# A change to a kernel

A Trainium2 kernel in Tile. Each change is traced through the code before it is run; then its result is given, and at the end why.

## The inputs

From the reference program:

~~~python
D_MODEL = 1024
BATCH = 1
SEQ = 1024
DEPTH = 1
D_MIX = D_MODEL
HEAD_DIM = 64
D_ATTN = D_MIX // 2
D_CONV = D_MIX - D_ATTN
N_HEADS = D_ATTN // HEAD_DIM
N_KV_HEADS = 2
GQA_GROUP = N_HEADS // N_KV_HEADS
D_KV = N_KV_HEADS * HEAD_DIM
WINDOW = 128
BLOCK = WINDOW
CONV_WIDTH = 31
N_BUCKETS = 32
MAX_DISTANCE = 128
D_FF = 2816
FFN_CONV_WIDTH = 3
LN_EPS = 1e-5
DEEPNORM_ALPHA = (2.0 * DEPTH) ** 0.25
DEEPNORM_BETA = (8.0 * DEPTH) ** -0.25
Q_END = D_ATTN
K_END = Q_END + D_KV
V_END = K_END + D_KV
A_END = V_END + D_CONV
D_IN = A_END + D_CONV
kernel_name = "hybrid_swa_sink_conformer_convffn_deepnorm"
_first_inputs = setup_inputs
_narrow_inputs = setup_inputs
~~~

The reference program's inputs, by name, type and shape:

~~~text
x: float32 [1, 1024, 1024]
w_in: float32 [1, 1024, 1792]
b_in: float32 [1, 1792]
attn_sinks: float32 [1, 8]
rel_bias_table: float32 [32, 8]
conv_dw_w: float32 [1, 31, 512]
conv_dw_b: float32 [1, 512]
conv_ln_g: float32 [1, 512]
conv_ln_b: float32 [1, 512]
attn_out_gain: float32 [1, 512]
conv_out_gain: float32 [1, 512]
w_out: float32 [1, 1024, 1024]
b_out: float32 [1, 1024]
ln1_g: float32 [1, 1024]
ln1_b: float32 [1, 1024]
w_up: float32 [1, 1024, 5632]
ffn_dw_w: float32 [1, 3, 5632]
ffn_dw_b: float32 [1, 5632]
w_down: float32 [1, 2816, 1024]
ln2_g: float32 [1, 1024]
ln2_b: float32 [1, 1024]
~~~

## The kernel

This version passes the check below.

~~~python
from contextlib import ExitStack
import math
import numpy as np
import concourse.bass as bass
import concourse.tile as tile
from concourse import mybir
from concourse._compat import with_exitstack
F32 = mybir.dt.float32
F32R = mybir.dt.float32r
AF = mybir.ActivationFunctionType
ALU = mybir.AluOpType
P = 128
S = 1024
D = 1024
KT = D // P
NH = 8
HD = 64
DA = 512
W = 128
NB = S // W
HALF = 512
TB = HALF // P
KW = 31
DFF = 2816
NC = DFF // P
NBUCKET = 32
EPS = 1e-5
ALPHA = 2.0 ** 0.25
NEG = -1e30
LINE = 384
GROUP = 2
ALONE = 6
SCRIPT = ('0hx00j0hxixxiiiacaaaaaaaaaaaaannnaaagaggqqgaaaqkqoAAAoAAAAAo'
          'ACAoAAllAANAAAANAlAlfNfAOOOfOffLLLLsffffsss')
SKEW = (1, 2, 5)
KOFF = (4, 5)
AHEAD = 1
LNM = (0, 0, 1, 1)
XM = (1, 1)
PT = {'x0': 'AT', 'x1': 'AS', 'glu0': 'AS', 'glu1': 'A', 'kv0': 'A', 'kv1': 'A', 'q0': 'AN', 'q1': 'A', 'v0': 'T', 'v1': 'T',
      'tail': 'T', 'out0': 'A', 'out1': 'A', 'ln0': 'A', 'ln1': 'A', 'up0': 'AY', 'up1': 'AY', 'down0': 'SNY', 'down1': 'S'}
PS = {'A': 2, 'S': 2, 'T': 2, 'Y': 1, 'N': 1}
UNIT = 512
BASE = 384
D0 = 74
LANES = {
    'raw': [D0, D0 + 2, D0 + 4], 'wh': [D0 + i for i in range(6, 12)], 'wl': [D0 + i for i in range(12, 17)],
    'z': [D0 + i for i in (17, 18, 19)], 'cy': [D0 + i for i in range(20, 28)], 'p': [D0 + i for i in range(28, 32)],
    'hank': [D0 + i for i in range(28, 32)], 'bias': [D0 + i for i in range(32, 36)], 'sq': [D0 + 36],
    'nsum': [8, 9], 'nz': [10], 'nsq': [48, 49, 50, 51], 'ph': [52, 54],
    'bo': [D0 + 20], 'g1': [D0 + 22], 'b1': [D0 + 20],
    'oh': [16, 17, 18, 19, 20, 21], 'ol': [22, 23, 24, 25, 26, 27], 'or': [28, 30],
    'gh': [40, 41, 42, 43], 'gl': [44, 45, 46, 47],
}
LANES_NORM1 = {'nsum': [68, 69], 'nz': [70], 'nsq': [64, 65, 66, 67]}
LANES_OUT1 = {'bo': [32], 'oh': [48, 49, 50, 51, 52], 'ol': [53, 54, 55, 38, 39], 'or': [34, 36]}
LANES_FFN = {'gh': [D0 + i for i in range(28, 32)], 'gl': [D0 + i for i in range(24, 28)]}
LANES_JOINT = {'z': [D0 + i for i in (17, 18, 19, 36)],
               'ts': [D0 + i for i in (32, 33, 34)], 'u': [D0 + i for i in (20, 21, 22, 23, 35)]}
FREE = [i for a in (0, 1, 2, 3, 5) for i in range(8 * a, 8 * a + 8)]
LANES_END = {'g2': [D0 + 32], 'b2': [D0 + 34], 'gh': FREE[0:6], 'gl': FREE[6:12], 'dh': FREE[12:24], 'dl': FREE[24:36]}
@with_exitstack
def hybrid_layer_kernel(
    ctx: ExitStack,
    tc: tile.TileContext,
    x, w_in, b_in, attn_sinks, rel_bias_table, conv_dw_w, conv_dw_b,
    conv_ln_g, conv_ln_b, attn_out_gain, conv_out_gain, w_out, b_out,
    ln1_g, ln1_b, w_up, ffn_dw_w, ffn_dw_b, w_down, ln2_g, ln2_b,
    c_mats, c_line, out,
):
    nc = tc.nc
    ps = ctx.enter_context(tc.tile_pool(name="ps", bufs=4, space=bass.MemoryType.PSUM))
    dr = ctx.enter_context(tc.tile_pool(name="dr", bufs=1, space=bass.MemoryType.DRAM))
    lanes = {k: list(v) for k, v in LANES.items()}
    turn = {}
    placed = {}
    def at(byte, shape, dt=F32, tag="t"):
        key = (byte, tuple(shape), dt)
        if key not in placed:
            placed[key] = nc.alloc_sbuf_tensor_at(f"{tag}_{len(placed)}", list(shape), dt, offset=BASE + byte)[:]
        return placed[key]
    def sbt(shape, tag, dt=F32):
        lane = lanes[tag]
        k = turn.get(tag, 0) % len(lane)
        turn[tag] = k + 1
        return at(lane[k] * 4 * UNIT, shape, dt, tag)
    def psA(shape=(P, 512)):
        return ps.tile(list(shape), F32, name="psA", tag="A", bufs=PS["A"])
    def psB(shape=(P, 512), tag="T"):
        return ps.tile(list(shape), F32, name="ps" + tag, tag=tag, bufs=PS[tag])
    ps_turn = {}
    def psk(key, shape=(P, 512)):
        tags = PT[key]
        k = ps_turn[key] = ps_turn.get(key, -1) + 1
        return psB(shape, tags[k % len(tags)])
    def f(ap):
        return ap.bitcast(F32)
    order = mybir.DependencyInfo(mybir.DependencyClass.NoSync, mybir.DependencyReason.DATA)
    last_load = [None]
    last_bulk = [None]
    def chain(first, last):
        if last_bulk[0] is not None:
            tc.add_manual_dep(first.ins, last_bulk[0].ins.name, order, reason="matrix products keep their order")
        last_bulk[0] = last
    last_tap = [None]
    def tap(i):
        if last_tap[0] is not None:
            tc.add_manual_dep(i.ins, last_tap[0].ins.name, order, reason="one convolution tap at a time")
        last_tap[0] = i
    def load(dst, src):
        i = nc.sync.dma_start(out=dst, in_=src).ins
        if last_load[0] is not None:
            tc.add_manual_dep(i, last_load[0].name, order, reason="loads keep their order")
        last_load[0] = i
    tiny = at(111 * 4 * UNIT, [P, 408], F32, "tiny")
    rings, top = {}, [0]
    def ring(tag, w, n):
        if tag not in rings:
            rings[tag] = [top[0], 0, n]
            top[0] += w * n
        r = rings[tag]
        o = r[0] + r[1] % r[2] * w
        r[1] += 1
        return tiny[:, o:o + w]
    HC = 4 * (KW - 1 + HALF)
    def hconv_area(H):
        return at((56 + 8 * H) * 4 * UNIT, [P, 4, KW - 1 + HALF], F32, "hconv")
    def early(o, n, parts=P):
        return at(56 * 4 * UNIT + 4 * (HC + o), [P, n], F32, "early")[0:parts, :]
    const = at(72 * 4 * UNIT, [P, 8 * P], F32, "const")
    ident = const[:, 0:P]
    nc.scalar.dma_start(out=ident, in_=c_mats[0])
    ones = const[:, P:2 * P]
    nc.vector.memset(ones, 1.0 / 512.0)
    ones1 = const[:, 2 * P:3 * P]
    nc.vector.memset(ones1, 1.0)
    par = const[:, 3 * P:6 * P].rearrange("p (i c) -> p i c", c=P)
    carry = const[:, 6 * P:6 * P + 4 * NC].rearrange("p (u t) -> p u t", t=2)
    small = const[:, 6 * P + 4 * NC:]
    mhalf = small[:, 0:4]
    nc.vector.memset(mhalf, -0.5)
    bq8 = small[:, 4:8]
    sink = small[:, 8:16]
    nsink = small[:, 16:24]
    flip = early(0, P)
    nc.scalar.dma_start(out=flip, in_=c_mats[1])
    def r128(ap):
        return ap.rearrange("(r c) -> r c", c=P)
    pr1 = early(1 * P, P)
    pr2 = early(2 * P, P)
    pr3 = early(3 * P, P)
    nc.vector.memset(pr1, 0.0)
    nc.vector.memset(pr2, 0.0)
    nc.vector.memset(pr3, 0.0)
    def head_rows(dst, src):
        for g in range(2):
            nc.scalar.dma_start(
                out=dst[:, g * HD:(g + 1) * HD],
                in_=src[g * 256:(g + 1) * 256].rearrange("(i d) -> i d", d=HD))
    head_rows(pr1[0:4, :], b_in[0:512])
    nc.scalar.dma_start(out=pr1[4:14, :], in_=r128(b_in[512:1792]))
    nc.scalar.dma_start(out=pr1[14:18, :], in_=r128(conv_dw_b))
    nc.scalar.dma_start(out=pr2[0:124, :], in_=conv_dw_w.rearrange("k (r c) -> (k r) c", c=P))
    nc.scalar.dma_start(out=pr1[18:22, :], in_=r128(conv_ln_g))
    nc.scalar.dma_start(out=pr1[22:26, :], in_=r128(conv_ln_b))
    head_rows(pr1[26:30, :], attn_out_gain)
    nc.scalar.dma_start(out=pr1[30:34, :], in_=r128(conv_out_gain))
    nc.scalar.dma_start(out=pr1[34:78, :], in_=r128(ffn_dw_b))
    nc.scalar.dma_start(out=pr1[78:122, :], in_=r128(ffn_dw_w[2]))
    nc.scalar.dma_start(out=pr3[0:88, :], in_=ffn_dw_w[0:2].rearrange("k (r c) -> (k r) c", c=P))
    def parameters():
        tp = psB()
        for i, pr in enumerate((pr1, pr2, pr3)):
            nc.tensor.transpose(out=tp[:, i * P:(i + 1) * P], in_=pr, identity=ident)
        nc.vector.tensor_copy(out=par, in_=tp[:, 0:3 * P].rearrange("p (i c) -> p i c", c=P))
        nc.vector.tensor_scalar(out=bq8, in0=par[:, 0, 0:4], scalar1=0.125, scalar2=None, op0=ALU.mult)
    def pcol(t, i):
        return par[:, t, i:i + 1]
    bk, bv = pcol(0, 4), pcol(0, 5)
    ba = [pcol(0, 6 + i) for i in range(4)]
    bg = [pcol(0, 10 + i) for i in range(4)]
    cdb = [pcol(0, 14 + i) for i in range(4)]
    clg = [pcol(0, 18 + i) for i in range(4)]
    clb = [pcol(0, 22 + i) for i in range(4)]
    gain = [pcol(0, 26 + i) for i in range(8)]
    fdb = [pcol(0, 34 + i) for i in range(2 * NC)]
    fw = [[pcol(2, i) for i in range(2 * NC)], [pcol(2, 44 + i) for i in range(2 * NC)],
          [pcol(0, 78 + i) for i in range(2 * NC)]]
    def cdw(k, c):
        return pcol(1, k * 4 + c)
    def split_part(part, tags=("wh", "wl")):
        n, m = part.shape[1], part.shape[2]
        h = sbt([P, n, m], tags[0], F32R)
        nc.scalar.copy(out=h, in_=part)
        l = sbt([P, n, m], tags[1], F32R)
        nc.gpsimd.tensor_tensor(out=l, in0=part, in1=f(h), op=ALU.subtract)
        return [h[:, j, :] for j in range(n)], [l[:, j, :] for j in range(n)]
    def split_weights(src_dma, shape=(P, KT, P), tags=("wh", "wl", "raw")):
        raw = sbt(list(shape), tags[2])
        for dst, src in src_dma(raw):
            load(dst, src)
        n = shape[1]
        hs, ls = [], []
        for k in range(2):
            h, l = split_part(raw[:, k * n // 2:(k + 1) * n // 2, :], tags)
            hs += h
            ls += l
        return hs, ls
    def cols(w, c0):
        wv = w.rearrange("(kt p) m -> p kt m", p=P)
        return lambda raw: [(raw, wv[:, :, c0:c0 + P])]
    def qcols(i):
        def g(raw):
            r = []
            for k in range(2):
                c0 = k * 256 + i * HD
                r.append((raw[:, :, k * HD:(k + 1) * HD],
                          w_in.rearrange("(kt p) m -> p kt m", p=P)[:, :, c0:c0 + HD]))
            return r
        return g
    def mm3(o, wh, wl, xh, xl):
        m = []
        for kt in range(KT):
            m.append(nc.tensor.matmul(out=o, lhsT=wh[kt], rhs=xh[kt], start=kt == 0, stop=False))
            m.append(nc.tensor.matmul(out=o, lhsT=wh[kt], rhs=xl[kt], start=False, stop=False))
        for kt in range(KT):
            m.append(nc.tensor.matmul(out=o, lhsT=wl[kt], rhs=xh[kt], start=False, stop=kt == KT - 1))
        chain(m[0], m[-1])
    def transpose_split(src, xh, xl, t, key):
        for q in range(2):
            b = psk(key)
            for k in range(4):
                kt = q * 4 + k
                nc.tensor.transpose(out=b[:, k * P:(k + 1) * P], in_=src[:, kt * P:(kt + 1) * P], identity=ident)
            bv_ = b.rearrange("p (k t) -> p k t", t=P)
            hd = xh[q][:, :, t * P:(t + 1) * P]
            nc.scalar.copy(out=hd, in_=bv_)
            nc.vector.tensor_tensor(out=xl[q][:, :, t * P:(t + 1) * P], in0=bv_, in1=f(hd), op=ALU.subtract)
    def bcast_row(v, tag):
        t = sbt([P, D], tag)
        load(t, v.partition_broadcast(P))
        return t
    def rsqrt_eps(out_, in_, n, tag="rv"):
        v = ring(tag, 4, 4)
        nc.vector.tensor_scalar(out=v[:, 0:n], in0=in_, scalar1=EPS, scalar2=None, op0=ALU.add)
        nc.gpsimd.tensor_tensor(out=out_, in0=v[:, 0:n], in1=mhalf[:, 0:n], op=ALU.pow)
    def row_stats(r):
        st = ring("st", 12, 2).rearrange("p (a b) -> p a b", a=2)
        for i in range(2):
            nc.vector.bn_stats(out=st[:, i, :], in_=r[:, i * 512:(i + 1) * 512])
        mv = ring("mv", 2, 2)
        nc.vector.bn_aggr(out=mv, in_=st.rearrange("p a b -> p (a b)"))
        rstd = ring("rstd", 1, 2)
        rsqrt_eps(rstd, mv[:, 1:2], 1)
        return mv, rstd
    def layer_norm_rows(r, g, b, H):
        mv, rstd = row_stats(r)
        if LNM[H]:
            nc.vector.scalar_tensor_tensor(out=r, in0=r, scalar=mv[:, 0:1], in1=g, op0=ALU.subtract, op1=ALU.mult)
            nc.vector.scalar_tensor_tensor(out=r, in0=r, scalar=rstd, in1=b, op0=ALU.mult, op1=ALU.add)
        else:
            nc.vector.tensor_scalar(out=r, in0=r, scalar1=mv[:, 0:1], scalar2=rstd, op0=ALU.subtract, op1=ALU.mult)
            nc.gpsimd.tensor_tensor(out=r, in0=r, in1=g, op=ALU.mult)
            nc.vector.tensor_tensor(out=r, in0=r, in1=b, op=ALU.add)
    xT = {}
    qT = {}
    vp = {}
    hconv = {}
    yA, yC, sA, sC = {}, {}, {}, {}
    x1T = {}
    acc = {}
    def area(i):
        return at(i * 4 * 4 * UNIT, [P, 4, HALF], F32R, "x")
    def pair(i):
        return area(2 * i), area(2 * i + 1)
    kt_ = at(36 * 4 * UNIT, [P, 2, S], F32R, "kh")
    kh, kl = kt_[:, 0, :], kt_[:, 1, :]
    def load_x(H):
        (h0, l0), (h1, l1) = pair(2 * H), pair(2 * H + 1)
        xT[H] = ((h0, h1), (l0, l1))
        for t in range(TB):
            xr = sbt([P, D], "raw")
            r0 = (H * TB + t) * P
            load(xr, x[r0:r0 + P, :])
            transpose_split(xr, (h0, h1), (l0, l1), t, "x%d" % H)
            yield
    def glu(H, c):
        xh, xl = [[x_[kt // 4][:, kt % 4, :] for kt in range(KT)] for x_ in xT[H]]
        wa = split_weights(cols(w_in, 768 + c * P))
        pa = psk("glu%d" % H)
        mm3(pa, *wa, xh, xl)
        wg = split_weights(cols(w_in, 1280 + c * P))
        pg = psk("glu%d" % H)
        mm3(pg, *wg, xh, xl)
        sg = sbt([P, HALF], "z")
        nc.scalar.activation(out=sg, in_=pg, func=AF.Sigmoid, bias=bg[c], scale=1.0)
        hc = hconv_area(H)[:, c, :]
        hconv[H, c] = hc
        if H == 0:
            nc.vector.memset(hc[:, 0:KW - 1], 0.0)
        else:
            nc.vector.tensor_copy(out=hc[:, 0:KW - 1], in_=hconv[0, c][:, HALF:HALF + KW - 1])
        nc.vector.scalar_tensor_tensor(out=hc[:, KW - 1:], in0=pa, scalar=ba[c], in1=sg, op0=ALU.add, op1=ALU.mult)
    def proj_kv(H):
        xh, xl = [[x_[kt // 4][:, kt % 4, :] for kt in range(KT)] for x_ in xT[H]]
        w = split_weights(cols(w_in, 512))
        p = psk("kv%d" % H)
        mm3(p, *w, xh, xl)
        kf = sbt([P, HALF], "z")
        nc.scalar.activation(out=kf, in_=p, func=AF.Identity, bias=bk, scale=1.0)
        sl = slice(H * HALF, (H + 1) * HALF)
        nc.scalar.copy(out=kh[:, sl], in_=kf)
        nc.gpsimd.tensor_tensor(out=kl[:, sl], in0=kf, in1=f(kh[:, sl]), op=ALU.subtract)
        w = split_weights(cols(w_in, 640))
        p = psk("kv%d" % H)
        mm3(p, *w, xh, xl)
        vf = sbt([P, HALF], "z")
        nc.scalar.activation(out=vf, in_=p, func=AF.Identity, bias=bv, scale=1.0)
        b = psk("v%d" % H)
        for t in range(TB):
            nc.tensor.transpose(out=b[:, t * P:(t + 1) * P], in_=vf[:, t * P:(t + 1) * P], identity=ident)
        vp_ = []
        for t in range(TB):
            v = at(((32 if H == 0 else 48) + t) * 4 * UNIT, [P, 2, 2, P], F32R, "vpad")
            nc.gpsimd.memset(f(v), 0.0)
            for g in range(2):
                cs = slice(g * HD, (g + 1) * HD)
                src = b[:, t * P + g * HD:t * P + (g + 1) * HD]
                nc.scalar.copy(out=v[:, 0, g, cs], in_=src)
                nc.vector.tensor_tensor(out=v[:, 1, g, cs], in0=src, in1=f(v[:, 0, g, cs]), op=ALU.subtract)
            vp_.append(v)
        vp[H] = vp_
    def proj_q(H):
        xh, xl = [[x_[kt // 4][:, kt % 4, :] for kt in range(KT)] for x_ in xT[H]]
        qh, ql = pair(5 if H == 0 else 0)
        qT[H] = (qh, ql)
        for i in range(4):
            w = split_weights(qcols(i))
            p = psk("q%d" % H)
            mm3(p, *w, xh, xl)
            qf = sbt([P, HALF], "z")
            nc.scalar.activation(out=qf, in_=p, func=AF.Identity, bias=bq8[:, i:i + 1], scale=0.125)
            nc.scalar.copy(out=qh[:, i, :], in_=qf)
            nc.gpsimd.tensor_tensor(out=ql[:, i, :], in0=qf, in1=f(qh[:, i, :]), op=ALU.subtract)
            yield
    def conv_pair(H, c0, dst):
        KO = KOFF[H]
        extra = {}
        for i, c in enumerate((c0, c0 + 1)):
            for k in range(KO):
                slot = 2 * i if k == 0 else 1
                prod = at(64 * 4 * UNIT + 4 * (HC + slot * HALF), [P, HALF], F32, "cp")
                nc.scalar.mul(out=prod, in_=hconv[H, c][:, k:k + HALF], mul=cdw(k, c))
                if k == 0:
                    extra[c] = prod
                else:
                    nc.gpsimd.tensor_tensor(out=extra[c], in0=extra[c], in1=prod, op=ALU.add)
        for k in range(KW - 1, KO - 1, -1):
            for c in (c0, c0 + 1):
                src = hconv[H, c][:, k:k + HALF]
                if k == KW - 1:
                    tap(nc.vector.tensor_scalar(out=dst[c], in0=src, scalar1=cdw(k, c), scalar2=cdb[c],
                                                op0=ALU.mult, op1=ALU.add))
                else:
                    tap(nc.vector.scalar_tensor_tensor(out=dst[c], in0=src, scalar=cdw(k, c), in1=dst[c],
                                                       op0=ALU.mult, op1=ALU.add))
            if k % 8 == 0:
                yield
        for c in (c0, c0 + 1):
            nc.gpsimd.tensor_tensor(out=dst[c], in0=dst[c], in1=extra[c], op=ALU.add)
    def conv(H):
        y = [sbt([P, HALF], "cy") for c in range(4)]
        for c0 in (0, 2):
            yield from conv_pair(H, c0, y)
        cyt[H] = y
    def conv_norm(H):
        y = cyt[H]
        mean = psB(tag="N")
        sums = [sbt([P, HALF], "nsum") for _ in range(2)]
        for i in range(2):
            nc.gpsimd.tensor_tensor(out=sums[i], in0=y[2 * i], in1=y[2 * i + 1], op=ALU.add)
        nc.gpsimd.tensor_tensor(out=sums[0], in0=sums[0], in1=sums[1], op=ALU.add)
        nc.tensor.matmul(out=mean, lhsT=ones, rhs=sums[0], start=True, stop=True)
        var = psB((P, 4), "N")
        sqs = []
        for c in range(4):
            nc.vector.tensor_tensor(out=y[c], in0=y[c], in1=mean, op=ALU.subtract)
            sq = sbt([P, HALF], "nsq")
            nc.scalar.square(out=sq, in_=y[c])
            sqs.append(sq)
        yield
        for t in range(TB):
            for c in range(4):
                nc.tensor.matmul(out=var[:, t:t + 1], lhsT=sqs[c][:, t * P:(t + 1) * P], rhs=ones[:, 0:1],
                                 start=c == 0, stop=c == 3)
        rstd = ring("crstd", 4, 2)
        rsqrt_eps(rstd, var, 4, "nrv")
        dg = sbt([P, TB, P], "nz")
        for t in range(TB):
            nc.vector.tensor_scalar(out=dg[:, t, :], in0=ident, scalar1=rstd[:, t:t + 1], scalar2=None, op0=ALU.mult)
        rb = psB(tag="N")
        nc.tensor.matmul(out=rb, lhsT=ones1, rhs=dg, start=True, stop=True)
        yield
        yh, yl = [[a[:, c, :] for c in range(4)] for a in pair(1)]
        sqs = []
        for c in range(4):
            nc.vector.tensor_tensor(out=y[c], in0=y[c], in1=rb, op=ALU.mult)
            nc.scalar.activation(out=y[c], in_=y[c], func=AF.Silu, bias=clb[c], scale=clg[c])
            nc.scalar.mul(out=yh[c], in_=y[c], mul=gain[4 + c])
            nc.vector.scalar_tensor_tensor(out=yl[c], in0=y[c], scalar=gain[4 + c], in1=f(yh[c]),
                                           op0=ALU.mult, op1=ALU.subtract)
            sq = sbt([P, HALF], "nsq")
            nc.scalar.square(out=sq, in_=y[c])
            sqs.append(sq)
        ms = psB((P, 4), "N")
        for t in range(TB):
            for c in range(4):
                nc.tensor.matmul(out=ms[:, t:t + 1], lhsT=sqs[c][:, t * P:(t + 1) * P], rhs=ones[:, 0:1],
                                 start=c == 0, stop=c == 3)
        s = ring("sC", 4, 2)
        rsqrt_eps(s, ms, 4, "nrv")
        yC[H] = (yh, yl)
        sC[H] = s
        yield
    def attn(H):
        bias = bias_t[0]
        s = ring("sA", 4, 2)
        sA[H] = s
        yp, pts, phs, sqs = {}, {}, {}, {}
        units = [(t, g, pr) for t in range(TB) for g in range(2) for pr in range(2)]
        def front(u):
            t, g, pr = u
            b = H * TB + t
            qh, ql = [a[:, :, t * P:(t + 1) * P] for a in qT[H]]
            gs = slice(g * HD, (g + 1) * HD)
            k0 = max(b - 1, 0) * P
            ks = slice(k0, k0 + 2 * P)
            lo = P if b == 0 else 0
            nk = 2 * P - lo
            sc = psB((P, 2, 2 * W), "S")
            pt = sbt([P, 2, 2 * W], "p")
            sm = ring("sm", 8, 6)
            m, nm, es, den = [sm[:, 2 * k:2 * k + 2] for k in range(4)]
            for i in range(2):
                for n, (a, c) in enumerate(((qh, kh), (qh, kl), (ql, kh))):
                    nc.tensor.matmul(out=sc[:, i, :], lhsT=a[gs, 2 * pr + i, :], rhs=c[gs, ks],
                                     start=n == 0, stop=n == 2)
            h0 = g * 4 + pr * 2
            for i in range(2):
                nc.vector.tensor_tensor_reduce(
                    out=pt[:, i, lo:], in0=sc[:, i, 0:nk], in1=bias[h0 // 2][:, i, lo:], op0=ALU.add, op1=ALU.max,
                    scale=1.0, scalar=-3.0e38, accum_out=m[:, i:i + 1])
            hs = slice(h0, h0 + 2)
            nc.vector.scalar_tensor_tensor(out=nm, in0=m, scalar=-1.0, in1=nsink[:, hs], op0=ALU.mult, op1=ALU.min)
            nc.vector.tensor_tensor(out=es, in0=sink[:, hs], in1=nm, op=ALU.add)
            for i in range(2):
                nc.scalar.activation(out=pt[:, i, lo:], in_=pt[:, i, lo:], func=AF.Exp, bias=nm[:, i:i + 1],
                                     scale=1.0, accum_out=den[:, i:i + 1])
            nc.scalar.activation(out=es, in_=es, func=AF.Exp)
            nc.vector.tensor_tensor(out=den, in0=den, in1=es, op=ALU.add)
            nc.vector.reciprocal(out=den, in_=den)
            for i in range(2):
                nc.gpsimd.tensor_scalar(out=pt[:, i, lo:], in0=pt[:, i, lo:], scalar1=den[:, i:i + 1],
                                        scalar2=1.0, op0=ALU.mult, op1=ALU.mult)
            pts[u] = pt
        def mid(u):
            b = H * TB + u[0]
            pt = pts.pop(u)
            tb = psB((P, 2, 2 * P))
            pT = sbt([P, 2, 2, 2 * P], "ph", F32R)
            k0 = 1 if b == 0 else 0
            for kb in range(k0, 2):
                for i in range(2):
                    nc.tensor.transpose(out=tb[:, kb, i * P:(i + 1) * P], in_=pt[:, i, kb * P:(kb + 1) * P],
                                        identity=ident)
            nc.scalar.copy(out=pT[:, 0, k0:2, :], in_=tb[:, k0:2, :])
            nc.vector.tensor_tensor(out=pT[:, 1, k0:2, :], in0=tb[:, k0:2, :], in1=f(pT[:, 0, k0:2, :]),
                                    op=ALU.subtract)
            phs[u] = pT
        def back(u):
            t, g, pr = u
            b = H * TB + t
            if (g, pr) == (0, 0):
                yp[t] = psB(tag="Y")
            pT = phs.pop(u)
            ph, pl = pT[:, 0], pT[:, 1]
            o = yp[t][:, pr * 2 * P:(pr + 1) * 2 * P]
            k0 = 1 if b == 0 else 0
            for kb in range(k0, 2):
                kblk = b - 1 + kb
                vh, vl = [vp[kblk // TB][kblk % TB][:, i, g, :] for i in range(2)]
                first = g == 0 and pr == 0 and kb == k0
                last = g == 1 and pr == 1 and kb == 1
                nc.tensor.matmul(out=o, lhsT=vh, rhs=ph[:, kb, :], start=first, stop=False)
                nc.tensor.matmul(out=o, lhsT=vh, rhs=pl[:, kb, :], start=False, stop=False)
                nc.tensor.matmul(out=o, lhsT=vl, rhs=ph[:, kb, :], start=False, stop=last)
            if (g, pr) == (1, 1):
                yh, yl = [a[:, :, t * P:(t + 1) * P] for a in qT[H]]
                yv = yp[t].rearrange("p (i q) -> p i q", q=P)
                for i in range(4):
                    nc.scalar.mul(out=yh[:, i], in_=yv[:, i], mul=gain[i])
                for i in range(4):
                    nc.vector.scalar_tensor_tensor(out=yl[:, i], in0=yv[:, i], scalar=gain[i], in1=f(yh[:, i]),
                                                   op0=ALU.mult, op1=ALU.subtract)
                sq = sbt([P, HALF], "sq")
                nc.scalar.square(out=sq, in_=yp[t])
                sqs[t] = sq
                yA[b] = (yh, yl)
        def tail(t):
            ms = psk("tail", (P, 4))
            for i in range(4):
                nc.tensor.matmul(out=ms[:, 0:1], lhsT=sqs[t][:, i * P:(i + 1) * P], rhs=ones[:, 0:1],
                                 start=i == 0, stop=i == 3)
            rsqrt_eps(s[:, t:t + 1], ms[:, 0:1], 1)
        n = len(units)
        m0, b0, t0 = SKEW
        for k in range(n + t0):
            if k < n:
                front(units[k])
            if 0 <= k - m0 < n:
                mid(units[k - m0])
            if 0 <= k - b0 < n:
                back(units[k - b0])
            if k >= t0 and (k - t0) % 4 == 3:
                tail((k - t0) // 4)
            yield
    def wout_rows(c0, q0):
        def g(raw):
            r = []
            for j in range(4):
                c = c0 + j
                if c < 4:
                    for k in range(2):
                        rows = slice(k * 256 + c * HD, k * 256 + (c + 1) * HD)
                        r.append((raw[k * HD:(k + 1) * HD, j, :], w_out[rows, q0:q0 + 256]))
            if c0 >= 4:
                r = [(raw, w_out[c0 * P:(c0 + 4) * P, q0:q0 + 256].rearrange("(c p) n -> p c n", p=P))]
            return r
        return g
    def split_wout(c0, q0):
        return split_weights(wout_rows(c0, q0), (P, 4, 256), ("oh", "ol", "or"))
    cyt = {}
    bias_t = {}
    def out_proj(H):
        ych, ycl = yC[H]
        bo = bcast_row(b_out, "bo")
        for t in range(TB):
            b = H * TB + t
            a = at((56 + 2 * b) * 4 * UNIT, [P, D], F32, "acc")
            acc[b] = a
            load(a, x[b * P:(b + 1) * P, :])
            if XM[H]:
                nc.vector.scalar_tensor_tensor(out=a, in0=a, scalar=ALPHA, in1=bo, op0=ALU.mult, op1=ALU.add)
            else:
                nc.scalar.mul(out=a, in_=a, mul=ALPHA)
                nc.gpsimd.tensor_tensor(out=a, in0=a, in1=bo, op=ALU.add)
        for q in range(4):
            wa = split_wout(0, q * 256)
            wc = split_wout(4, q * 256)
            for t in range(TB):
                b = H * TB + t
                cs = slice(q * 256, (q + 1) * 256)
                yah, yal = yA[b]
                ts_ = slice(t * P, (t + 1) * P)
                pa = psk("out%d" % H, (P, 2, 256))
                m = []
                for c in range(4):
                    m.append(nc.tensor.matmul(out=pa[:, 0, :], lhsT=yah[:, c, :], rhs=wa[0][c], start=c == 0, stop=False))
                    m.append(nc.tensor.matmul(out=pa[:, 0, :], lhsT=yah[:, c, :], rhs=wa[1][c], start=False, stop=False))
                    m.append(nc.tensor.matmul(out=pa[:, 0, :], lhsT=yal[:, c, :], rhs=wa[0][c], start=False, stop=c == 3))
                for c in range(4):
                    m.append(nc.tensor.matmul(out=pa[:, 1, :], lhsT=ych[c][:, ts_], rhs=wc[0][c], start=c == 0, stop=False))
                    m.append(nc.tensor.matmul(out=pa[:, 1, :], lhsT=ych[c][:, ts_], rhs=wc[1][c], start=False, stop=False))
                    m.append(nc.tensor.matmul(out=pa[:, 1, :], lhsT=ycl[c][:, ts_], rhs=wc[0][c], start=False, stop=c == 3))
                if H == 0:
                    chain(m[0], m[-1])
                a = acc[b][:, cs]
                nc.vector.scalar_tensor_tensor(out=a, in0=pa[:, 0, :], scalar=sA[H][:, t:t + 1], in1=a,
                                               op0=ALU.mult, op1=ALU.add)
                nc.vector.scalar_tensor_tensor(out=a, in0=pa[:, 1, :], scalar=sC[H][:, t:t + 1], in1=a,
                                               op0=ALU.mult, op1=ALU.add)
            yield
    def ln1(H, g, b):
        (h0, l0), (h1, l1) = [pair(i) for i in ((2, 3) if H == 0 else (4, 6))]
        xh, xl = (h0, h1), (l0, l1)
        x1T[H] = (xh, xl)
        for t in range(TB):
            a = acc[H * TB + t]
            layer_norm_rows(a, g, b, H)
            transpose_split(a, xh, xl, t, "ln%d" % H)
            nc.scalar.mul(out=a, in_=a, mul=ALPHA)
            yield
    def up_branch(H, u):
        xh, xl = [[x_[kt // 4][:, kt % 4, :] for kt in range(KT)] for x_ in x1T[H]]
        w = split_weights(cols(w_up, u * P))
        p = psk("up%d" % H)
        mm3(p, *w, xh, xl)
        z = sbt([P, HALF], "z")
        nc.scalar.activation(out=z, in_=p, func=AF.Identity, bias=fdb[u], scale=fw[2][u])
        if H == 0:
            nc.vector.tensor_copy(out=carry[:, u, :], in_=p[:, HALF - 2:HALF])
        nc.vector.scalar_tensor_tensor(out=z[:, 1:], in0=p[:, 0:HALF - 1], scalar=fw[1][u], in1=z[:, 1:],
                                       op0=ALU.mult, op1=ALU.add)
        nc.vector.scalar_tensor_tensor(out=z[:, 2:], in0=p[:, 0:HALF - 2], scalar=fw[0][u], in1=z[:, 2:],
                                       op0=ALU.mult, op1=ALU.add)
        if H == 1:
            nc.vector.scalar_tensor_tensor(out=z[:, 0:1], in0=carry[:, u, 1:2], scalar=fw[1][u], in1=z[:, 0:1],
                                           op0=ALU.mult, op1=ALU.add)
            nc.vector.scalar_tensor_tensor(out=z[:, 0:2], in0=carry[:, u, :], scalar=fw[0][u], in1=z[:, 0:2],
                                           op0=ALU.mult, op1=ALU.add)
        return z
    def up(H, c):
        zg = up_branch(H, c)
        nc.scalar.activation(out=zg, in_=zg, func=AF.Silu)
        zu = up_branch(H, NC + c)
        nc.vector.tensor_tensor(out=zu, in0=zu, in1=zg, op=ALU.mult)
        gh, gl = sbt([P, HALF], "gh", F32R), sbt([P, HALF], "gl", F32R)
        nc.scalar.copy(out=gh, in_=zu)
        nc.vector.tensor_tensor(out=gl, in0=zu, in1=f(gh), op=ALU.subtract)
        return gh, gl
    def wdown(c, tags=("wh", "wl", "raw")):
        return split_weights(lambda raw: [(raw.rearrange("p k m -> p (k m)"), w_down[c * P:(c + 1) * P, :])],
                             (P, 2, HALF), tags)
    def down(H, gs, ws, after=None):
        for t in range(TB):
            a = acc[H * TB + t]
            tsl = slice(t * P, (t + 1) * P)
            for ch in range(2):
                p = psk("down%d" % H)
                n = len(gs)
                for j in range(n):
                    gh, gl = gs[j]
                    wh, wl = [w[ch] for w in ws[j]]
                    nc.tensor.matmul(out=p, lhsT=gh[:, tsl], rhs=wh, start=j == 0, stop=False)
                    nc.tensor.matmul(out=p, lhsT=gh[:, tsl], rhs=wl, start=False, stop=False)
                    nc.tensor.matmul(out=p, lhsT=gl[:, tsl], rhs=wh, start=False, stop=j == n - 1)
                asl = a[:, ch * 512:(ch + 1) * 512]
                nc.vector.tensor_tensor(out=asl, in0=p, in1=asl, op=ALU.add)
            if after is not None:
                after(t)
    def ffn(H, cs):
        for c0 in range(0, len(cs), GROUP):
            group = cs[c0:c0 + GROUP]
            gs = []
            for c in group:
                gs.append(up(H, c))
                yield
            ws = [wdown(c) for c in group]
            down(H, gs, ws)
            yield
    left = {}
    turns = [0]
    sums = {n: [[a[:, k, :] for k in range(4)] for a in pair(i)] for n, i in ((1, 5), (3, 0), (2, 1), (4, 2))}
    def add(o, *terms):
        (x0, s0), (x1, s1) = terms[0], terms[1]
        nc.vector.tensor_tensor(out=o, in0=x0, in1=x1, op=ALU.add if s1 > 0 else ALU.subtract)
        for x_, s_ in terms[2:]:
            nc.vector.tensor_tensor(out=o, in0=o, in1=x_, op=ALU.add if s_ > 0 else ALU.subtract)
    def keep(n, k, o):
        h, l = [x_[k] for x_ in sums[n]]
        nc.scalar.copy(out=h, in_=o)
        nc.gpsimd.tensor_tensor(out=l, in0=o, in1=f(h), op=ALU.subtract)
    def left_sums():
        a1h, a1l = x1T[1]
        a2h, a2l = x1T[0]
        o = {}
        for k in range(4):
            p1h, p1l, p2h, p2l = [[f(a[i][:, k, :]) for i in range(2)] for a in (a1h, a1l, a2h, a2l)]
            for n in (1, 3, 2):
                o[n] = sbt([P, HALF], "u")
                if n == 1:
                    add(o[n], (p2h[0], 1), (p2h[1], 1), (p2l[0], 1), (p2l[1], 1))
                elif n == 3:
                    add(o[n], (p1h[0], 1), (p2h[0], -1), (p1l[0], 1), (p2l[0], -1))
                else:
                    add(o[n], (o[1], 1), (p1h[0], -1), (p1l[0], -1))
                keep(n, k, o[n])
            yield
    def last_sum():
        a1h, a1l = x1T[1]
        a2h, a2l = x1T[0]
        for k in range(4):
            o = sbt([P, HALF], "u")
            s2h, s2l = [f(x_[k]) for x_ in sums[2]]
            add(o, (f(a1h[1][:, k, :]), 1), (s2h, -1), (f(a1l[1][:, k, :]), 1), (s2l, -1))
            keep(4, k, o)
        def ks(a):
            return [a[:, k, :] for k in range(4)]
        left.update({1: (ks(a1h[0]), ks(a1l[0])), 2: (ks(a1h[1]), ks(a1l[1])), 3: sums[4], 4: (ks(a2h[1]), ks(a2l[1])),
                     5: sums[1], 6: sums[2], 7: sums[3]})
    def product(o, n, w):
        wh, wl = w
        xh, xl = left[n]
        m = []
        for k in range(4):
            m.append(nc.tensor.matmul(out=o, lhsT=wh[k], rhs=xh[k], start=k == 0, stop=False))
            m.append(nc.tensor.matmul(out=o, lhsT=wh[k], rhs=xl[k], start=False, stop=False))
        for k in range(4):
            m.append(nc.tensor.matmul(out=o, lhsT=wl[k], rhs=xh[k], start=False, stop=k == 3))
        chain(m[0], m[-1])
    def conv3(src, u, before):
        z = sbt([P, HALF], "z")
        nc.scalar.activation(out=z, in_=src, func=AF.Identity, bias=fdb[u], scale=fw[2][u])
        nc.vector.scalar_tensor_tensor(out=z[:, 1:], in0=src[:, 0:HALF - 1], scalar=fw[1][u], in1=z[:, 1:],
                                       op0=ALU.mult, op1=ALU.add)
        nc.vector.scalar_tensor_tensor(out=z[:, 2:], in0=src[:, 0:HALF - 2], scalar=fw[0][u], in1=z[:, 2:],
                                       op0=ALU.mult, op1=ALU.add)
        if before is not None:
            nc.vector.scalar_tensor_tensor(out=z[:, 0:1], in0=before[:, 1:2], scalar=fw[1][u], in1=z[:, 0:1],
                                           op0=ALU.mult, op1=ALU.add)
            nc.vector.scalar_tensor_tensor(out=z[:, 0:2], in0=before, scalar=fw[0][u], in1=z[:, 0:2],
                                           op0=ALU.mult, op1=ALU.add)
        return z
    def gated(zg, zu):
        nc.scalar.activation(out=zg, in_=zg, func=AF.Silu)
        nc.vector.tensor_tensor(out=zu, in0=zu, in1=zg, op=ALU.mult)
        gh, gl = sbt([P, HALF], "gh", F32R), sbt([P, HALF], "gl", F32R)
        nc.scalar.copy(out=gh, in_=zu)
        nc.vector.tensor_tensor(out=gl, in0=zu, in1=f(gh), op=ALU.subtract)
        return gh, gl
    def joint_up(c):
        raws = []
        for u in (c, NC + c):
            raw = sbt([P, KT, P], "raw")
            for dst, src in cols(w_up, u * P)(raw):
                load(dst, src)
            raws.append(raw)
        (b11, b21), (b12, b22) = [(r[:, 0:4, :], r[:, 4:8, :]) for r in raws]
        def tsum(x0, x1):
            t = sbt([P, 4, P], "ts")
            nc.vector.tensor_tensor(out=t, in0=x0, in1=x1, op=ALU.subtract)
            return t
        def prod(n, b):
            o = (psA, psB)[turns[0] % 2]()
            turns[0] += 1
            product(o, n, split_part(b))
            return o
        def usum(o, x0, x1):
            nc.vector.tensor_tensor(out=o, in0=x0, in1=x1, op=ALU.add)
        c11, c12, c21, c22 = [sbt([P, HALF], "u") for _ in range(4)]
        p1 = prod(1, b11)
        nc.scalar.copy(out=c11, in_=p1)
        t1 = tsum(b12, b11)
        t2 = tsum(b22, t1)
        p6 = prod(6, t2)
        usum(c12, p6, c11)
        t3 = tsum(b22, b12)
        p7 = prod(7, t3)
        usum(c21, p7, c12)
        p2 = prod(2, b21)
        usum(c11, p2, c11)
        zg1 = conv3(c11, c, None)
        p5 = prod(5, t1)
        usum(c22, p5, c21)
        zu0 = conv3(c22, NC + c, None)
        usum(c12, p5, c12)
        t4 = tsum(b21, t2)
        p4 = prod(4, t4)
        usum(c21, p4, c21)
        zg0 = conv3(c21, c, None)
        halo(zg1, c21, c)
        p3 = prod(3, b22)
        usum(c12, p3, c12)
        zu1 = conv3(c12, NC + c, c22[:, HALF - 2:])
        return gated(zg0, zu0), gated(zg1, zu1)
    def halo(z, before, u):
        nc.vector.scalar_tensor_tensor(out=z[:, 0:1], in0=before[:, HALF - 1:], scalar=fw[1][u], in1=z[:, 0:1],
                                       op0=ALU.mult, op1=ALU.add)
        nc.vector.scalar_tensor_tensor(out=z[:, 0:2], in0=before[:, HALF - 2:], scalar=fw[0][u], in1=z[:, 0:2],
                                       op0=ALU.mult, op1=ALU.add)
    def joint(cs, between):
        for c0 in range(0, len(cs), GROUP):
            group = cs[c0:c0 + GROUP]
            gs = [joint_up(c) for c in group]
            if c0 + GROUP >= len(cs):
                between()
            ws = [wdown(c) for c in group]
            for H in range(2):
                down(H, [g[H] for g in gs], ws)
    def finish(H, t, g, b):
        a = acc[H * TB + t]
        layer_norm_rows(a, g, b, 2 + H)
        r0 = (H * TB + t) * P
        nc.scalar.dma_start(out=out[r0:r0 + P, :], in_=a)
    def finish_last(H, t, g, b):
        a = acc[H * TB + t]
        r0 = (H * TB + t) * P
        mv, rstd = row_stats(a)
        shift = ring("shift", 1, 2)
        nc.vector.scalar_tensor_tensor(out=shift, in0=mv[:, 0:1], scalar=-1.0, in1=rstd, op0=ALU.mult, op1=ALU.mult)
        c0, c1 = slice(0, 512), slice(512, D)
        nc.scalar.activation(out=a[:, c1], in_=a[:, c1], func=AF.Identity, bias=shift, scale=rstd)
        nc.vector.scalar_tensor_tensor(out=a[:, c0], in0=a[:, c0], scalar=mv[:, 0:1], in1=g[:, c0],
                                       op0=ALU.subtract, op1=ALU.mult)
        nc.vector.scalar_tensor_tensor(out=a[:, c0], in0=a[:, c0], scalar=rstd, in1=b[:, c0],
                                       op0=ALU.mult, op1=ALU.add)
        nc.sync.dma_start(out=out[r0:r0 + P, c0], in_=a[:, c0])
        nc.vector.tensor_tensor(out=a[:, c1], in0=a[:, c1], in1=g[:, c1], op=ALU.mult)
        nc.vector.tensor_tensor(out=a[:, c1], in0=a[:, c1], in1=b[:, c1], op=ALU.add)
        nc.scalar.dma_start(out=out[r0:r0 + P, c1], in_=a[:, c1])
    def ffn_last(H, gs, cs, g, b):
        gs = gs + [up(H, c) for c in cs[len(gs):]]
        ws = [wdown(c, ("dh", "dl", "raw")) for c in cs]
        def after(t):
            (finish if t < TB - 1 else finish_last)(H, t, g, b)
        down(H, gs, ws, after)
    def drain(*gens):
        gens = list(gens)
        while gens:
            for g in list(gens):
                try:
                    next(g)
                except StopIteration:
                    gens.remove(g)
    def rel_line():
        oneh = early(4 * P, LINE, NBUCKET + 1)
        nc.scalar.dma_start(out=oneh, in_=c_line)
        tab = early(4 * P + LINE, NH, NBUCKET + 1)
        nc.vector.memset(tab, 1.0)
        nc.scalar.dma_start(out=tab[0:NBUCKET, :], in_=rel_bias_table)
        nc.scalar.dma_start(out=sink, in_=attn_sinks.partition_broadcast(P))
        nc.vector.tensor_scalar(out=nsink, in0=sink, scalar1=-1.0, scalar2=None, op0=ALU.mult)
        lps = psB()
        nc.tensor.matmul(out=lps[0:NH, 0:LINE], lhsT=tab, rhs=oneh, start=True, stop=True)
        line = early(4 * P + LINE + NH, LINE, NH)
        nc.vector.tensor_copy(out=line, in_=lps[0:NH, 0:LINE])
        dline = dr.tile([NH, LINE], F32, name="dline")
        nc.scalar.dma_start(out=dline, in_=line)
        dl = dline[0:NH, 0:2 * W]
        hank = []
        for h2 in range(NH // 2):
            hank.append(sbt([P, 2, 2 * W], "hank"))
            nc.scalar.dma_start(
                out=hank[h2],
                in_=bass.AP(tensor=dl.tensor, offset=dl.offset + 2 * h2 * LINE, ap=[[1, P], [LINE, 2], [1, 2 * W]]))
        return hank
    def rel_spread(hank):
        bias = []
        for h2 in range(NH // 2):
            bp = psB()
            nc.tensor.matmul(out=bp, lhsT=flip, rhs=hank[h2], start=True, stop=True)
            bias.append(sbt([P, 2, 2 * W], "bias"))
            nc.scalar.copy(out=bias[h2].rearrange("p h k -> p (h k)"), in_=bp)
        return bias
    def glus(H):
        for c in range(4):
            glu(H, c)
            yield
    alone, both = list(range(ALONE)), list(range(ALONE, NC))
    def once(step):
        step()
        yield
    def line_bias():
        hank = rel_line()
        yield
        bias_t[0] = rel_spread(hank)
        yield
    norm1 = []
    def first_norm():
        norm1.extend((bcast_row(ln1_g, 'g1'), bcast_row(ln1_b, 'b1')))
        yield from ln1(0, *norm1)
    def second_conv_norm():
        lanes.update(LANES_NORM1)
        yield from conv_norm(1)
    def second_out():
        lanes.update(LANES_OUT1)
        for i, _ in enumerate(out_proj(1)):
            if i == 1:
                lanes.update(LANES_FFN)
            yield
    def second_norm():
        lanes.update(LANES_JOINT)
        yield from ln1(1, *norm1)
    steps = {'0': glus(0), 'h': line_bias(), 'j': once(lambda: proj_kv(0)), 'i': proj_q(0), 'x': load_x(1),
             'c': conv(0), 'a': attn(0), 'n': conv_norm(0), 'g': glus(1), 'k': once(lambda: proj_kv(1)),
             'q': proj_q(1), 'A': attn(1), 'o': out_proj(0), 'l': first_norm(), 'C': conv(1),
             'N': second_conv_norm(), 'f': ffn(0, alone), 'O': second_out(), 'L': second_norm(),
             's': left_sums()}
    drain(load_x(0))
    parameters()
    for k in SCRIPT:
        if k in 'cC':
            drain(steps[k])
        else:
            next(steps[k], None)
    drain(*steps.values())
    last_sum()
    first = []
    def between():
        lanes.update(LANES_END)
        first.extend(up(1, c) for c in alone[:AHEAD])
    joint(both, between)
    g2, b2 = bcast_row(ln2_g, 'g2'), bcast_row(ln2_b, 'b2')
    for t in range(TB):
        finish(0, t, g2, b2)
    ffn_last(1, first, alone, g2, b2)
_INS = ['x', 'w_in', 'b_in', 'attn_sinks', 'rel_bias_table', 'conv_dw_w', 'conv_dw_b', 'conv_ln_g', 'conv_ln_b',
        'attn_out_gain', 'conv_out_gain', 'w_out', 'b_out', 'ln1_g', 'ln1_b', 'w_up', 'ffn_dw_w', 'ffn_dw_b',
        'w_down', 'ln2_g', 'ln2_b']
def _constants():
    mats = np.stack([np.eye(P, dtype=np.float32), np.fliplr(np.eye(P, dtype=np.float32))])
    line = np.zeros((NBUCKET + 1, LINE), np.float32)
    for s in range(LINE):
        d = 2 * W - 1 - s
        if 0 <= d < W:
            half = NBUCKET // 2
            b = d if d < half else min(half + int(math.log(d / half) / math.log(W / half) * (NBUCKET - half)), NBUCKET - 1)
            line[b, s] = 1.0
        else:
            line[NBUCKET, s] = NEG
    return mats, line
def kernel(**inputs):
    import concourse.bacc as _bacc
    from concourse.bass_utils import run_bass_kernel_spmd as _run
    nc = _bacc.Bacc("TRN2", target_bir_lowering=False, num_devices=1, dynamic_dma_scratch_size=256)
    arrays, args = {}, []
    mats, line = _constants()
    given = dict(inputs)
    for name in _INS + ['c_mats', 'c_line']:
        if name == 'c_mats':
            a = mats
        elif name == 'c_line':
            a = line
        else:
            a = np.ascontiguousarray(given[name])
            if name != 'rel_bias_table':
                a = a.reshape(a.shape[1:])
        arrays[f"in_{name}"] = a
        args.append(nc.dram_tensor(f"in_{name}", a.shape, mybir.dt.from_np(a.dtype), kind="ExternalInput").ap())
    args.append(nc.dram_tensor("out_0", (S, D), F32, kind="ExternalOutput").ap())
    nc.alloc_sbuf_tensor("held", [P, (BASE - 384) // 4 + 111 * UNIT + 408], F32)
    with tile.TileContext(nc, auto_bufs=True, schedule_with_timeline_sim=True) as tc:
        hybrid_layer_kernel(tc, *args)
    r = _run(nc, [arrays], core_ids=[0])
    return r.results[0]["out_0"].reshape(1, S, D)
~~~

## The check

Each version is built for the chip and then run in the instruction-level simulator with its race detector on. The run must end, and the outputs must be finite and agree with the reference within bounds. A version can fail by a data race, a semaphore race, a deadlock, NaN or inf, wrong values, a read of memory that it has not written, or a refusal by the build. The simulator fills memory that was never written with NaN and refuses most reads of bytes that still belong to an earlier tile. Tile gives a tile its slot at its first write; tiles of one tag take their slots in the order in which the code first writes them, while other ready work may be reordered; a deadlock over slots is found when the kernel is built. The race detector takes semaphore waits and drains, with what follows from them, as order. Queue order serves between TensorE's matmuls and transposes, except in the row-tile case below; on another engine it does not order a compute instruction's write after an earlier compute instruction's read, whatever the distance. It also counts as data races, when nothing orders them, two engines on one PSUM bank and 32-partition quadrant, reads included; two matmuls from different row tiles of one tiling mode into one bank and quadrant; and two Pool instructions in which different Q7 cores both read or both write the same 16 partitions, the cores being counted from each operand's start partition. A wait on an engine's compute instruction covers its earlier compute instructions. Most reads of SBUF or PSUM bytes last written under another tensor's name are refused, padding included.

## Change 1, to the kernel above

~~~diff
--- before.py
+++ after.py
@@ -38,6 +38,7 @@
 LNM = (0, 0, 1, 1)
 XM = (1, 1)
 PT = {'x0': 'AT', 'x1': 'AS', 'glu0': 'AS', 'glu1': 'A', 'kv0': 'A', 'kv1': 'A', 'q0': 'AN', 'q1': 'A', 'v0': 'T', 'v1': 'T',
+      'joint': 'ATSATSYN',
       'tail': 'T', 'out0': 'A', 'out1': 'A', 'ln0': 'A', 'ln1': 'A', 'up0': 'AY', 'up1': 'AY', 'down0': 'SNY', 'down1': 'S'}
 PS = {'A': 2, 'S': 2, 'T': 2, 'Y': 1, 'N': 1}
 UNIT = 512
@@ -56,9 +57,10 @@
 LANES_OUT1 = {'bo': [32], 'oh': [48, 49, 50, 51, 52], 'ol': [53, 54, 55, 38, 39], 'or': [34, 36]}
 LANES_FFN = {'gh': [D0 + i for i in range(28, 32)], 'gl': [D0 + i for i in range(24, 28)]}
 LANES_JOINT = {'z': [D0 + i for i in (17, 18, 19, 36)],
-               'ts': [D0 + i for i in (32, 33, 34)], 'u': [D0 + i for i in (20, 21, 22, 23, 35)]}
+               'ts': [D0 + i for i in (32, 33, 34)], 'u': [D0 + i for i in (20, 21, 22, 23)],
+               'wl': [D0 + i for i in (12, 13, 14, 15, 16, 35)]}
 FREE = [i for a in (0, 1, 2, 3, 5) for i in range(8 * a, 8 * a + 8)]
-LANES_END = {'g2': [D0 + 32], 'b2': [D0 + 34], 'gh': FREE[0:6], 'gl': FREE[6:12], 'dh': FREE[12:24], 'dl': FREE[24:36]}
+LANES_END = {'g2': [D0 + 32], 'b2': [D0 + 34], 'wl': [D0 + i for i in range(12, 17)], 'gh': FREE[0:6], 'gl': FREE[6:12], 'dh': FREE[12:24], 'dl': FREE[24:36]}
 @with_exitstack
 def hybrid_layer_kernel(
     ctx: ExitStack,
@@ -621,23 +623,28 @@
     def wdown(c, tags=("wh", "wl", "raw")):
         return split_weights(lambda raw: [(raw.rearrange("p k m -> p (k m)"), w_down[c * P:(c + 1) * P, :])],
                              (P, 2, HALF), tags)
-    def down(H, gs, ws, after=None):
-        for t in range(TB):
-            a = acc[H * TB + t]
-            tsl = slice(t * P, (t + 1) * P)
-            for ch in range(2):
-                p = psk("down%d" % H)
-                n = len(gs)
-                for j in range(n):
-                    gh, gl = gs[j]
+    def down(H, gs, ws, after=None, key=None, together=1):
+        units = [(t, ch) for t in range(TB) for ch in range(2)]
+        n = len(gs)
+        for u0 in range(0, len(units), together):
+            block = units[u0:u0 + together]
+            p = [psk(key or "down%d" % H) for _ in block]
+            m = []
+            for j in range(n):
+                gh, gl = gs[j]
+                for o, (t, ch) in zip(p, block):
+                    tsl = slice(t * P, (t + 1) * P)
                     wh, wl = [w[ch] for w in ws[j]]
-                    nc.tensor.matmul(out=p, lhsT=gh[:, tsl], rhs=wh, start=j == 0, stop=False)
-                    nc.tensor.matmul(out=p, lhsT=gh[:, tsl], rhs=wl, start=False, stop=False)
-                    nc.tensor.matmul(out=p, lhsT=gl[:, tsl], rhs=wh, start=False, stop=j == n - 1)
-                asl = a[:, ch * 512:(ch + 1) * 512]
-                nc.vector.tensor_tensor(out=asl, in0=p, in1=asl, op=ALU.add)
-            if after is not None:
-                after(t)
+                    m.append(nc.tensor.matmul(out=o, lhsT=gh[:, tsl], rhs=wh, start=j == 0, stop=False))
+                    m.append(nc.tensor.matmul(out=o, lhsT=gh[:, tsl], rhs=wl, start=False, stop=False))
+                    m.append(nc.tensor.matmul(out=o, lhsT=gl[:, tsl], rhs=wh, start=False, stop=j == n - 1))
+            if key is not None:
+                chain(m[0], m[-1])
+            for o, (t, ch) in zip(p, block):
+                asl = acc[H * TB + t][:, ch * 512:(ch + 1) * 512]
+                nc.vector.tensor_tensor(out=asl, in0=o, in1=asl, op=ALU.add)
+                if after is not None and ch == 1:
+                    after(t)
     def ffn(H, cs):
         for c0 in range(0, len(cs), GROUP):
             group = cs[c0:c0 + GROUP]
@@ -711,12 +718,12 @@
             nc.vector.scalar_tensor_tensor(out=z[:, 0:2], in0=before, scalar=fw[0][u], in1=z[:, 0:2],
                                            op0=ALU.mult, op1=ALU.add)
         return z
-    def gated(zg, zu):
-        nc.scalar.activation(out=zg, in_=zg, func=AF.Silu)
-        nc.vector.tensor_tensor(out=zu, in0=zu, in1=zg, op=ALU.mult)
+    def gated(zg, zu, o):
+        nc.scalar.activation(out=o, in_=zg, func=AF.Silu)
+        nc.vector.tensor_tensor(out=o, in0=zu, in1=o, op=ALU.mult)
         gh, gl = sbt([P, HALF], "gh", F32R), sbt([P, HALF], "gl", F32R)
-        nc.scalar.copy(out=gh, in_=zu)
-        nc.vector.tensor_tensor(out=gl, in0=zu, in1=f(gh), op=ALU.subtract)
+        nc.scalar.copy(out=gh, in_=o)
+        nc.vector.tensor_tensor(out=gl, in0=o, in1=f(gh), op=ALU.subtract)
         return gh, gl
     def joint_up(c):
         raws = []
@@ -728,16 +735,15 @@
         (b11, b21), (b12, b22) = [(r[:, 0:4, :], r[:, 4:8, :]) for r in raws]
         def tsum(x0, x1):
             t = sbt([P, 4, P], "ts")
-            nc.vector.tensor_tensor(out=t, in0=x0, in1=x1, op=ALU.subtract)
+            nc.gpsimd.tensor_tensor(out=t, in0=x0, in1=x1, op=ALU.subtract)
             return t
         def prod(n, b):
-            o = (psA, psB)[turns[0] % 2]()
-            turns[0] += 1
+            o = psk("joint")
             product(o, n, split_part(b))
             return o
         def usum(o, x0, x1):
             nc.vector.tensor_tensor(out=o, in0=x0, in1=x1, op=ALU.add)
-        c11, c12, c21, c22 = [sbt([P, HALF], "u") for _ in range(4)]
+        c11, c12, c21 = [sbt([P, HALF], "u") for _ in range(3)]
         p1 = prod(1, b11)
         nc.scalar.copy(out=c11, in_=p1)
         t1 = tsum(b12, b11)
@@ -748,21 +754,24 @@
         p7 = prod(7, t3)
         usum(c21, p7, c12)
         p2 = prod(2, b21)
-        usum(c11, p2, c11)
-        zg1 = conv3(c11, c, None)
+        usum(p2, p2, c11)
+        zg1 = conv3(p2, c, None)
         p5 = prod(5, t1)
-        usum(c22, p5, c21)
-        zu0 = conv3(c22, NC + c, None)
+        t4 = tsum(b21, t2)
         usum(c12, p5, c12)
-        t4 = tsum(b21, t2)
+        usum(p5, p5, c21)
+        zu0 = conv3(p5, NC + c, None)
+        last = ring("last", 2, 4)
+        nc.scalar.copy(out=last, in_=p5[:, HALF - 2:])
         p4 = prod(4, t4)
-        usum(c21, p4, c21)
-        zg0 = conv3(c21, c, None)
-        halo(zg1, c21, c)
+        usum(p4, p4, c21)
+        zg0 = conv3(p4, c, None)
+        halo(zg1, p4, c)
+        g0 = gated(zg0, zu0, p5)
         p3 = prod(3, b22)
-        usum(c12, p3, c12)
-        zu1 = conv3(c12, NC + c, c22[:, HALF - 2:])
-        return gated(zg0, zu0), gated(zg1, zu1)
+        usum(p3, p3, c12)
+        zu1 = conv3(p3, NC + c, last)
+        return g0, gated(zg1, zu1, p4)
     def halo(z, before, u):
         nc.vector.scalar_tensor_tensor(out=z[:, 0:1], in0=before[:, HALF - 1:], scalar=fw[1][u], in1=z[:, 0:1],
                                        op0=ALU.mult, op1=ALU.add)
@@ -776,7 +785,7 @@
                 between()
             ws = [wdown(c) for c in group]
             for H in range(2):
-                down(H, [g[H] for g in gs], ws)
+                down(H, [g[H] for g in gs], ws, None, "joint", 4)
     def finish(H, t, g, b):
         a = acc[H * TB + t]
         layer_norm_rows(a, g, b, 2 + H)
~~~

### Trace

1. The hunks in order.
   - `PT` gains `'joint': 'ATSATSYN'`: PSUM tags A, T, S, Y, N.
   - `LANES_JOINT`: `u` drops lane D0+35, and `wl` gains it (6 lanes). `LANES_END` puts `wl` back to 5.
   - `down`: units in blocks of `together`, new `key`, chaining when keyed.
   - `gated`: new operand `o`; callers pass PSUM tiles.
   - `joint_up`: `tsum` moves to GpSimd; `prod` uses `psk("joint")`; `c22` is gone; p2, p5, p4, p3 are updated in place; new ring `last`; earlier `g0`.
   - `joint`: calls `down(..., None, "joint", 4)`.

2. PSUM budget. `psk` calls `psB(shape, tag)` with `bufs=PS[tag]`: 2+2+2+1+1 = 8 banks, as before. The string holds A twice, T twice, S twice, Y once and N once, so tile k of this key falls on the class of tile k-8.

3. Could a slot be wanted while its holder still needs later work? The products run p1, p6, p7, p2, p5, p4, p3. With the first call at k=0:
   - p1=A, p6=T, p7=S, p2=A, p5=T, p4=S, p3=Y. p5 lives until `gated(zg0, zu0, p5)`, p4 until `gated(zg1, zu1, p4)`.
   - Second call, k=7..13: N, A, T, S, A, T, S. Nothing of the first call is live in program order.
   - Inside a call at most p5 and p4, or p4 and p3, are held together, at adjacent positions. Even on Y and N they are separate tags.
   - Down blocks take four consecutive positions: k=14..17 is Y, N, A, T; k=18..21 is S, A, T, S. No four consecutive positions, wrap included, exceed the bufs.
   - A group uses 14+16 = 30 tiles, so the start shifts by 6; any window of 8 has the same counts.
   
   In program order every tile finds a slot whose earlier holder has already had its last use.

4. `between()` inserts `up(1, c)` with `up1` = 'AY', two tiles, on classes that `joint` also uses. By then both `joint_up` calls have finished with p4 and p5 in program order, and the up tiles are read before the downs. No slot cycle.

5. Does the new chain make a cycle? `chain(m[0], m[-1])` ties the first matmul of a block to the last of the previous chained product. All edges point backward in program order. The middle matmuls of other tiles may drift, but each tag's first writes keep code order, so the earliest unfinished tile waits only on earlier ones. Closed.

6. Accumulation in `down`. For n=2 the order is j=0: o0..o3, three matmuls each; j=1: the same. Each o is [P,512] F32, one full bank, so the interleaved groups sit in four banks. `start=j == 0` on the first of each clears only its own bank; the Trainium skill (PSUM page) puts the zero region at one 2 KiB bank by the written quadrants. The stop falls on the third matmul of j=1. The add uses `acc[H * TB + t]` with ch slices, right for units (0,0),(0,1),(1,0),(1,1) and then t=2,3. For `ffn` and `ffn_last`, `together=1` gives the old sequence, and `after(t)` fires after ch 1. Same meaning.

7. Arithmetic of `joint_up`. Old: c11=p1; c12=p6+p1; c21=p7+c12; c11=p2+c11; c22=p5+c21; c12+=p5; c21+=p4; c12+=p3. New: `usum(c12, p5, c12)` comes before `usum(p5, p5, c21)`, so c12 receives the raw product. Then p5 holds the old c22, p4 the old c21, p3 the old c12, and p2 the old c11. The factors t1..t4 are unchanged.

8. Is the halo of c22 lost when `gated` overwrites p5? `nc.scalar.copy(out=last, in_=p5[:, HALF - 2:])` precedes it, and `conv3(p3, NC + c, last)` reads `last[:, 1:2]` and `last`, the same two columns. `halo(zg1, p4, c)` reads p4 after its sum and before the second `gated` overwrites it. conv3 of p5 and p4 is complete in program order before each overwrite. Right values.

9. Ring space for `last`, in floats: st 24, mv 4, rstd 2, rv 16, nrv 16, crstd 8, sm 48, sA 8, sC 8, shift 2, last 8 = 144 of 408. With four slots of width 2, each is written just before its call's only reads.

10. Operand legality. `usum(p5, p5, c21)`: one PSUM input, one SBUF, F32 out to PSUM. `tensor_tensor(out=o, in0=zu, in1=o)`: again one PSUM input. `gl`: in0 PSUM, in1 SBUF. The Silu writes F32 to PSUM from ScalarE. The PSUM page allows one PSUM tensor input per VectorE instruction and 4-byte writes; all four fit. The in-place forms use identical patterns, and a PSUM operand keeps VectorE off its two-port modes, so the split-stream hazard does not arise.

11. `tsum` on GpSimd: inputs are raw halves and `ts` tiles, all SBUF, F32, partitions 0-127, so each core keeps its own 16. No PSUM operand. t2 reads t1 and t4 reads t2, at equal start partitions.

12. `ts` has three lanes and four tiles per call: t4 lands on t1's lane. `p5 = prod(5, t1)` with its `split_part(t1)` stands before `t4 = tsum(b21, t2)`, so t1's readers come first. The write after the Pool read of t1 is a dependency on the same placed tensor, which the framework's access history tracks and turns into a wait. The next call's t1 takes t2's lane, already dead.

13. `u` with four lanes: `left_sums` needs o[1], o[3], o[2] together, three. `last_sum` needs one. `joint_up` needs c11, c12, c21, three; c12 and c21 die within the call. Enough.

14. Lane D0+35 as `wl`. It was the fourth `bias` lane, read by `front` in attention 1. It becomes active at the first 'L'. Counting 'A' in SCRIPT: 3+5 in the first line, then 13 more before 'O', total 21, which equals 16+5 steps. All fronts are done before 'L', so no bias read follows. `ts` holds 32..34 only. `b2` at D0+34 spans 34 and 35, but its load comes after `joint`, when `wl` is back to 12..16 and the old tiles are consumed.

15. Change of `wl` length from 5 to 6 and back. Each switch happens between whole steps, with no live `wl` tile: `up` and `wdown` plus `down` finish within a step, and in `between()` the products are done. Afterwards wdown for two chunks holds four tiles in five consecutive lanes. `wh` keeps six. Each tile is written whole by the Pool subtraction before its matmul, so no stale tensor name is read.

16. `z` lanes: zg1, zu0, zg0, zu1 are four of four per call. `gh`/`gl`: g0 then g1, four tiles per group over four lanes, the same order as before; the downs consume them before the next group.

17. Bank conflicts: p5 is touched by VectorE (sums, taps), ScalarE (Identity, copy, Silu) and TensorE. All go through one tile, and same-bank pairs of two engines inside a tensor are serialised. Different live tiles do not share a bank.

18. Weighing. No value change, slot cycle or illegal operand was found. The riskiest new access is the Silu write into p5 while its last two columns are still needed; `nc.scalar.copy(out=last, in_=p5[:, HALF - 2:])` ahead of it closes that. Next is D0+35, closed by the count of 21 'A' steps. What remains is a builder effect on scheduling that the lines do not show. The forecast is that the version passes.

Verdict before the run: it passes the check (chance of passing: 88 in 100).

### Result

The version passed the check. It also gave the right result on a Trainium2 chip.

## Why change 1 passed

A near version read memory that it had not written, or went out of bounds:

~~~text
RuntimeError: Attempt to read data for sbuf tensor b2_161_8311 (id: 168) accessed memory that's potentially conflicting with
  - wl_146_4535 (line 82, id: 153)
~~~

From that version to this one:

~~~diff
--- before.py
+++ after.py
@@ -61,5 +61,5 @@
                'wl': [D0 + i for i in (12, 13, 14, 15, 16, 35)]}
 FREE = [i for a in (0, 1, 2, 3, 5) for i in range(8 * a, 8 * a + 8)]
-LANES_END = {'g2': [D0 + 32], 'b2': [D0 + 34], 'gh': FREE[0:6], 'gl': FREE[6:12], 'dh': FREE[12:24], 'dl': FREE[24:36]}
+LANES_END = {'g2': [D0 + 32], 'b2': [D0 + 34], 'wl': [D0 + i for i in range(12, 17)], 'gh': FREE[0:6], 'gl': FREE[6:12], 'dh': FREE[12:24], 'dl': FREE[24:36]}
 @with_exitstack
 def hybrid_layer_kernel(
@@ -757,6 +757,6 @@
         usum(p2, p2, c11)
         zg1 = conv3(p2, c, None)
+        p5 = prod(5, t1)
         t4 = tsum(b21, t2)
-        p5 = prod(5, t1)
         usum(c12, p5, c12)
         usum(p5, p5, c21)
~~~

The easiest place to break is lane `D0 + 35`, which `LANES_JOINT` newly gives to `wl`. `bcast_row(ln2_b, 'b2')` places a `[P, D]` row of 1024 floats at `D0 + 34`. With `UNIT` 512 it covers lanes `D0 + 34` and `D0 + 35`. It is loaded after `joint` and read by every `finish` and `finish_last`.

Meanwhile `ffn_last` still runs `up(1, c)` for five chunks: ten branches, twenty `wl` tiles. `between()` applies `LANES_END` before that, and its `'wl': [D0 + i for i in range(12, 17)]` takes lane 35 out of the rotation before `b2` arrives.

The near version's `LANES_END` had no `wl` entry, so the rotation stayed at six lanes. Twenty consecutive tiles over six lanes write `D0 + 35` at least three times after the `b2` load. The message names that pair: a read of `b2_161_8311` on memory conflicting with `wl_146_4535`. Which norm's read met it is not stated; likely a `scalar_tensor_tensor` with `in1=b`.

The deciding rule comes from the message and the check: most reads of bytes last written under another tensor's name are refused. The lane overlap comes from the code.

The trace in hindsight. The forecast was right. Step 14 decided it: `b2` "spans 34 and 35" and is loaded "when `wl` is back to 12..16". Step 15 supports it with four `wdown` tiles on five lanes. Step 12 covers the diff's other moved line: in the near version `t4` was written on `t1`'s lane before `prod(5, t1)` read it, which by the code gives wrong values and is not the fault in the message.

Step 18 is false where it says D0+35 is "closed by the count of 21 'A' steps". That count (8 + 13 = 16 + 5) closes only the old `bias` use; the `wl` entry in `LANES_END` closes the `b2` use. It also ranked the Silu write into `p5` above this lane.

The PSUM tag order, the ring sum of 144 and the 14 + 16 = 30 tiles of a group recount correctly. The result settles the doubt about slots under reordering for this build, and the chip run gave right values.

To carry over. When a rotating tag gains a hand-placed lane for one phase, list every later tensor whose full width covers that lane, and check that the tag gives the lane back before that tensor is loaded.
